# A change to a kernel

A Trainium2 kernel in raw Bass. Each change is traced through the code before it is run; then its result is given, and at the end why.

## The inputs

From the reference program:

~~~python
D_MODEL = 2048
BATCH = 1
SEQ = 256
DEPTH = 2
N_MIXERS = 4
WIDTH = D_MODEL
EPS = 1e-6
CONV_WIDTH = 31
HG_HEAD_DIM = 128
HG_HEADS = WIDTH // HG_HEAD_DIM
HG_CHUNK = 64
DA_HEAD_DIM = 128
DA_HEADS = WIDTH // (2 * DA_HEAD_DIM)
DA_V_DIM = 2 * DA_HEAD_DIM
ROPE_THETA = 500000.0
ROPE_DIM = DA_HEAD_DIM // 4
Q_BLOCK = 128
FN_GROUPS = 8
FN_GROUP_DIM = WIDTH // FN_GROUPS
N_CONV = len(range(0, DEPTH, N_MIXERS))
N_HGRN = len(range(1, DEPTH, N_MIXERS))
N_DIFF = len(range(2, DEPTH, N_MIXERS))
N_FNET = len(range(3, DEPTH, N_MIXERS))
DEPTH_2 = 1
MEM_LEN = 256
NEG = -1e30
BIG = 1e30
NSA_HEADS = 8
NSA_KV_HEADS = 2
NSA_GROUP = NSA_HEADS // NSA_KV_HEADS
NSA_DK = 128
NSA_DV = 128
CMP_LEN = 32
CMP_STRIDE = 16
CMP_HIDDEN = 256
SEL_BLOCK = 64
SEL_TOP = 16
WINDOW = 512
NSA_QBLOCK = 64
GLA_HEADS = 4
GLA_DK = 128
GLA_DV = 256
GLA_GATE_RANK = 16
GLA_GATE_NORM = 16.0
GLA_CHUNK = 64
D_MIX = NSA_HEADS * NSA_DV + GLA_HEADS * GLA_DV
MEM_HEADS = 4
MEM_DH = 128
def setup_inputs(seed=0):
    out = dict(first_inputs(seed))
    for name, value in second_inputs(seed + 1).items():
        if name != "x":
            out[name + "_2"] = value
    return out
def setup_inputs(seed=0):
    import zlib
    import numpy as np
    out = dict(_drawn_inputs(seed))
    spreads = {}
    factors = {'conv_norm': 3.038,
     'conv_ln_g': 3.765,
     'conv_ln_b': 4.4,
     'hgrn_o_norm': 4.997,
     'b_nsa_gate_2': 3.002,
     'g_q_2': 3.324,
     'g_kc_2': 8.0,
     'g_ks_2': 6.338,
     'g_kw_2': 6.245,
     'g_nsa_out_2': 3.0,
     'b_gk_2': 4.192,
     'g_gla_out_2': 3.59,
     'g_cross_2': 8.0,
     'g_mem_2': 8.0,
     'g_cq_2': 8.0,
     'g_ck_2': 8.0,
     'g_ffn_2': 8.0}
    for name, (base, spread) in spreads.items():
        noise = np.random.default_rng([zlib.crc32(name.encode()), seed]).standard_normal(out[name].shape)
        drawn = base * np.exp(spread * noise) if base else spread * noise
        out[name] = jnp.asarray(drawn.astype(out[name].dtype))
    for name, factor in factors.items():
        out[name] = (out[name] * factor).astype(out[name].dtype)
    return out
~~~

## The kernel

This version passes the check below. Parts that the changes do not touch are left out, as marked.

~~~python
from contextlib import ExitStack
import concourse.bass as bass
from concourse import mybir
import numpy as np
import math
F32 = mybir.dt.float32
F32R = mybir.dt.float32r
ACT = mybir.ActivationFunctionType
ALU = mybir.AluOpType
AX_X = mybir.AxisListType.X
P = 128
T = 256
D = 2048
# ... lines 14 to 27 left out
MEMH = 4
# ... lines 29 to 34 left out
C_MIXB = C_MIXA + 21
C_MEM = C_MIXB + 32
# ... lines 37 to 49 left out
R_MIXB = R_MIXA + 13
R_MEM = R_MIXB + 32
# ... lines 52 to 101 left out
    put("keep", np.tile(np.concatenate([(t % CH != 0), (t % CH != CH - 1)]).astype(float), (P, 1)))
# ... lines 103 to 144 left out
def wait(eng, sem, at):
    v = at.v if isinstance(at, At) else at
    if isinstance(v, int) and v <= 0:
        return
    eng.wait_ge(sem, v)
# ... lines 150 to 156 left out
    def wait(self, n):
        wait(self.eng, self.sem, At(self.base + n, self.per, self.i))
# ... lines 159 to 162 left out
def build(nc, x_in, mem_in, stream, vectors, constants, out):
    with ExitStack() as ctx:
# ... lines 165 to 179 left out
        class Layout:
            def __init__(self, at):
                self.at = at
            def __call__(self, name, shape, dt=F32):
                t = nc.alloc_sbuf_tensor_at(name, shape, dt, offset=self.at)
                size = 4
                for s in shape[1:]:
                    size *= s
                self.at += -(-size // 32) * 32
                assert self.at <= nc.sbuf_usable_end, (name, self.at)
                return t
        WORK = -(-nc.sbuf_base // 32) * 32
        at = Layout(WORK)
        RAW = at("RAW", [P, RING, CW])
        at = Layout(WORK)
        LO = at("LO", [P, RING, CW], F32R)
        WORK = at.at
        at = Layout(WORK)
        HN = at("HN", [P, 2, GRP, T])
        AFTER_HN = at.at
        at = Layout(WORK)
# ... lines 201 to 213 left out
        at = Layout(HXB_AT)
# ... lines 215 to 217 left out
        A = [ctx.enter_context(nc.psum_tensor(f"A{n}", [P, 512], F32)) for n in range(6)]
# ... lines 219 to 232 left out
        def vec(name, a=0, rows=P):
            if isinstance(a, At):
                a = a.v
            if isinstance(a, int):
                return VEC[0:rows, V_AT[name] + a:V_AT[name] + a + 1]
            return VEC[0:rows, bass.ds(a + V_AT[name], 1)]
# ... lines 239 to 241 left out
        def split_hi(act, c):
            if isinstance(c.v, int) and c.v >= C_END:
                return
            act.wait_ge(raw_ready[c.slot(RING)], (c.turn(RING) + 1).times(16).v)
            wait(act, mm_done, c - 3)
            nc.scalar.activation(HI[:, c.slot(RING), :], RAW[:, c.slot(RING), :], ACT.Copy).then_inc(hi_ready, 1)
        def split_lo(dve, c):
            if isinstance(c.v, int) and c.v >= C_END:
                return
            wait(dve, hi_ready, c + 1)
            nc.vector.tensor_tensor(LO[:, c.slot(RING), :], RAW[:, c.slot(RING), :],
                                    HI[:, c.slot(RING), :].bitcast(F32), ALU.subtract).then_inc(lo_ready, 1)
# ... lines 254 to 266 left out
        def product3(res, c, at, both, k, first, last, shared=False):
# ... lines 268 to 284 left out
        def gemm(pe, c, r, kt=KT, operand=None, paired=True, last_ready=None, within=None):
# ... lines 286 to 338 left out
        def evict(dve, c, r, out, rows=P):
            wait(dve, mm_done, c + 1)
            nc.vector.tensor_reduce(out, G[0:rows, r.slot(NG), :].rearrange("p (h t) -> p t h", h=2), AX_X,
                                    ALU.add).then_inc(g_free[r.slot(NG)], 1)
# ... lines 343 to 346 left out
        def was_scaled(eng, n):
            wait(eng, scaled, n + 1)
# ... lines 349 to 354 left out
        class Norm:
# ... lines 356 to 366 left out
            def root(self, act, out=None):
                act.wait_ge(n_ss, self.sq(KT))
                nc.scalar.activation(LR[:], A[self.bank][:, 0:T], ACT.Ln, bias=EPSC, scale=1.0 / D).then_inc(n_ln, 1)
                act.wait_ge(n_ln, self.roots() + 1)
                nc.scalar.activation((RR if out is None else out)[:], LR[:], ACT.Exp, scale=-0.5).then_inc(n_rr, 1)
            def rooted(self, dve):
                dve.wait_ge(n_rr, self.roots() + 1)
            def sums(self, pe):
                mean = A[self.bank][:, 0:T]
                pe.wait_ge(n_ss, self.sq(KT - 1))
                nc.tensor.matmul(mean, ONES, LR[:], start=True, stop=False)
                pe.wait_ge(n_sq, self.sq(KT))
                nc.tensor.matmul(mean, ONES, SQ[:, (KT - 1) % 2, :], start=False, stop=True).then_inc(n_ss, 1)
            def plan(self):
                return [(0, 0, 9), self.sums, (0, 9, KT - 1), (0, KT - 1, KT), (1, 0, KT)]
        def lo_part(dve, hh, src, g, before=0):
# ... lines 383 to 413 left out
        def start_dve(dve, n):
# ... lines 415 to 420 left out
            for g in range(1, KT // GRP):
                dve.wait_ge(n_sq, GRP * (g + 1))
                wait(dve, n_ss, g - 1)
                nc.vector.tensor_tensor(SZ[:, 0:4, :], SZ[:, 0:4, :], SZ[:, 4 * g:4 * g + 4, :], ALU.add).then_inc(n_ss, 1)
            dve.wait_ge(n_ss, 3)
            nc.vector.tensor_tensor(SZ[:, 0:2, :], SZ[:, 0:2, :], SZ[:, 2:4, :], ALU.add).then_inc(n_ss, 1)
            dve.wait_ge(n_ss, 4)
            nc.vector.tensor_tensor(LR[:], SZ[:, 0, :], SZ[:, 1, :], ALU.add).then_inc(n_ss, 1)
# ... lines 429 to 454 left out
        class Project:
# ... lines 456 to 485 left out
            def act(self, act):
                def feed(r, ft):
# ... lines 488 to 490 left out
                    nc.scalar.activation(tile(self.feeds[:, :, 0, :], ft), tile(X, ft), ACT.Copy,
                                         scale=vec(self.n.gain, ft)).then_inc(n_hx, 1)
# ... lines 493 to 513 left out
            def dve(self, dve):
# ... lines 515 to 518 left out
                def tiles(i, first=False, last=False):
                    for j in range(4):
# ... lines 521 to 525 left out
                        if self.n and not (first and j == 0):
                            wait(dve, n_sq, ft + self.n.sq(0))
                            wait(dve, n_ss, ft + self.n.sq(-1))
                            nc.vector.tensor_tensor(LR[:], LR[:], SQ[:, (ft - 1).slot(2), :], ALU.add).then_inc(n_ss, 1)
                            low(ft - 1)
                        wait(dve, mm_done, c + 1)
                        nc.vector.tensor_tensor(tile(X, ft), tile(X, ft), gres(r), ALU.add).then_inc(x_half, 1)
                        wait(dve, x_half, ft + (KT * self.m + 1))
                        nc.vector.tensor_tensor(tile(X, ft), tile(X, ft), G[:, r.slot(NG), T:2 * T], ALU.add).then_inc(g_free[r.slot(NG)], 1)
# ... lines 535 to 550 left out
        cv_tap, cv_done, cv_sq, cv_sums, cv_ln, cv_rr, cv_mu, cv_t, cv_act, cv_hh, cv_pad, cv_tap0, cv_dw = (
            sem(f"cv_{s}") for s in ("tap", "done", "sq", "sums", "ln", "rr", "mu", "t", "act", "hh", "pad", "tap0", "dw"))
# ... lines 553 to 566 left out
        def conv_pe(pe):
            def project(ft, m, within=None):
                gemm(pe, conv_chunk(ft, m), conv_result(ft, m), paired=False, within=within)
            def sums(ft):
                return {8: lambda pe: conv_sums(pe, At(ft))} if ft >= 0 else None
# ... lines 572 to 599 left out
        def conv_act(act):
            def square(ft):
                wait(act, cv_done, ft + 1)
                wait(act, cv_sums, ft - 1)
                nc.scalar.activation(SC[:, ft.slot(2), :], tile(CV, ft), ACT.Square).then_inc(cv_sq, 1)
# ... lines 605 to 612 left out
            def gate(z):
                wait(act, mm_done, conv_chunk(z, 2) + 1)
                r = conv_result(z, 2)
                nc.scalar.activation(SZ[:, z, :], gres(r), ACT.Silu).then_inc(g_free[r.slot(NG)], 1)
            for ft in range(KT):
# ... lines 618 to 626 left out
                nc.scalar.activation(DW[:, ft % 2, SUMS:], vec("dw_b", ft), ACT.Copy).then_inc(cv_dw, 1)
# ... lines 628 to 667 left out
        def conv_dve(dve):
# ... lines 669 to 677 left out
            for ft in range(KT):
# ... lines 679 to 695 left out
                nc.vector.tensor_tensor(CV[:, ft, :], accs[0], joined, ALU.add).then_inc(cv_done, 1)
# ... lines 697 to 753 left out
        def conv_pool(pool):
            def add(ft):
# ... lines 756 to 762 left out
                if ft:
                    nc.gpsimd.tensor_tensor(CQ, CQ, SC[:, ft % 2, :], ALU.add).then_inc(cv_sums, 1)
# ... lines 765 to 771 left out
        at = Layout(WORK)
# ... lines 773 to 819 left out
        def hgrn_pe(pe):
            def between(p):
                wait(pe, hg_ke, p + 1)
                wait(pe, hg_sx, p)
                for tt in range(2):
                    nc.tensor.matmul(A[1][:, tt * P:(tt + 1) * P], keys(tt),
                                     two(QS, query_block(0, 2 * tt + 1), query_block(1, 2 * tt)), start=True, stop=True)
                nc.tensor.matmul(A[1][:, 2 * P:3 * P], keys(2),
                                 two(QS, query_block(0, 2), QUERY_FAR[0]), start=True, stop=True)
                nc.tensor.matmul(A[1][:, 3 * P:4 * P], keys(3),
                                 two(QS, QUERY_FAR[1], query_block(1, 1)), start=True, stop=True).then_inc(hg_off, 1)
            def output(p):
                wait(pe, hg_sm, p.times(2) + 2)
                wait(pe, hg_sx, p + 1)
                wait(pe, hg_vt, p + 1)
                wait(pe, hg_og, p)
                for tt in range(2):
                    mm = nc.tensor.matmul(A[5][:, 0:T], VT[:, tt, :], SMB[:, tt * T:(tt + 1) * T], start=(tt == 0), stop=(tt == 1))
                mm.then_inc(hg_o, 1)
            def sums(p):
                wait(pe, hg_sq, p + 1)
                wait(pe, hg_vt, p + 1)
                nc.tensor.matmul(A[4][:, T:2 * T], ONES, SQ[:, 0, :], start=True, stop=True).then_inc(hg_ss, 1)
# ... lines 843 to 877 left out
        def hgrn_act(act):
            def gate(p):
                was_scaled(act, head_scaled(p, 4))
                wait(act, hg_y, p)
                nc.scalar.activation(SZH[:], ZG[:], ACT.Sigmoid).then_inc(hg_sc, 1)
            def between(p):
                wait(act, hg_off, p + 1)
                wait(act, hg_o, p)
                near = A[1][:, 0:T].rearrange("p (t m) -> p t m", t=2)
                nc.scalar.activation(SMB[:, P:3 * P], A[1][:, T:2 * T], ACT.Copy)
                nc.scalar.activation(SMB_OWN[0:CH, :, CH:P], near[0:CH, :, 0:CH], ACT.Copy)
                nc.scalar.activation(SMB_OWN[CH:P, :, 0:CH], near[CH:P, :, CH:P], ACT.Copy).then_inc(hg_sx, 1)
            def square(p):
                wait(act, hg_o, p + 1)
                wait(act, hg_ss, p)
                nc.scalar.activation(SQ[:, 0, :], A[5][:, 0:T], ACT.Square).then_inc(hg_sq, 1)
            def root(p):
                wait(act, hg_ss, p + 1)
                wait(act, hg_rr, p)
                nc.scalar.activation(LR[:], A[4][:, T:2 * T], ACT.Ln, bias=EPSC, scale=1.0 / P).then_inc(hg_ln, 1)
                wait(act, hg_ln, p + 1)
                wait(act, hg_og, p)
                nc.scalar.activation(RR[:], LR[:], ACT.Exp, scale=-0.5).then_inc(hg_rr, 1)
# ... lines 901 to 945 left out
            gate(last)
            between(last)
            high(last - 1)
            split_hi(act, At(C_HGO + 2))
            act.preload_act_table_set("natural_log_exp_and_others")
            square(last)
            root(last)
            high(last)
        def hgrn_dve(dve):
# ... lines 955 to 962 left out
            def both_ways(p):
                wait(dve, hg_sm, p.times(2) + 1)
                nc.vector.tensor_tensor(SMB_OWN[0:CH, :, 0:CH], SM[0:CH, 0, :, 0:CH], SM[0:CH, 1, :, 0:CH], ALU.add)
                nc.vector.tensor_tensor(SMB_OWN[CH:P, :, CH:P], SM[CH:P, 0, :, CH:P], SM[CH:P, 1, :, CH:P], ALU.add).then_inc(hg_sm, 1)
            def gate(p):
                wait(dve, hg_sc, p + 1)
                was_scaled(dve, head_scaled(p, 4))
                nc.vector.tensor_tensor(ZG[:], ZG[:], SZH[:], ALU.mult).then_inc(hg_zg, 1)
            def result(h, m, out):
                evict_scaled(dve, head_chunk(h, m), head_result(h, m), out)
            def ends(p):
# ... lines 974 to 992 left out
            def sums(h):
                for d in range(2):
                    wait(dve, hg_lf, h.times(2) + 1 + d)
                    wait(dve, hg_exp, h.times(3))
                    keep = con("keep", d * T, (d + 1) * T)
                    rev = (lambda v: v) if d == 0 else (lambda v: v[:, ::-1])
                    nc.vector.tensor_tensor_scan(rev(BC[:, d, :]), rev(keep), rev(LF[:, d, :]), 0.0, ALU.mult, ALU.add).then_inc(hg_d, 1)
                for d in range(2):
                    wait(dve, hg_d, h.times(4) + 1 + d)
                    b = BC[:, d, :].rearrange("p (c n) -> p c n", c=NCH)
                    m = b[:, :, mid(d):mid(d) + 1].broadcast_to([P, NCH, CH])
                    nc.vector.tensor_tensor(DB[:, d, :].rearrange("p (c n) -> p c n", c=NCH), b, m, ALU.subtract).then_inc(hg_d, 1)
            def decayed(h):
                was_scaled(dve, head_scaled(h, 2))
                wait(dve, hg_exp, h.times(3) + 3)
                wait(dve, hg_s, h)
                nc.vector.tensor_tensor(QT[:], QC[:].unsqueeze(1).broadcast_to([P, 2, T]), EQ[:], ALU.mult)
                for d in range(2):
                    v = h.v
                    one = OML[:, d, v:v + 1] if isinstance(v, int) else OML[:, d, bass.ds(v, 1)]
                    ins = nc.vector.scalar_tensor_tensor(KD[:, d, :], SA[:, d, :], one, EK[:, d, :], ALU.mult, ALU.mult)
                ins.then_inc(hg_qt, 1)
            def finish(p):
                wait(dve, hg_rr, p + 1)
                nc.vector.scalar_tensor_tensor(OG[:], A[5][:, 0:T], vec("o_norm"), RR[:], ALU.mult, ALU.mult).then_inc(hg_og, 1)
# ... lines 1018 to 1023 left out
            def head(h, p, pp):
                c = head_chunk(h, 0)
                split_lo(dve, c + 2)
# ... lines 1027 to 1036 left out
                if p:
                    ends(p)
                split_lo(dve, c + 3)
                if p:
                    gate(p)
                result(h, 1, SA[:, 1, :])
                split_lo(dve, c + 4)
# ... lines 1044 to 1047 left out
                split_lo(dve, c + 5)
                sums(h)
                wait(dve, hg_tr, h)
                result(h, 3, VF[:])
                split_lo(dve, c + 6)
                decayed(h)
# ... lines 1054 to 1058 left out
            ends(last)
# ... lines 1060 to 1064 left out
            gate(last)
            low(last - 1)
            split_lo(dve, At(C_HGO + 2))
# ... lines 1068 to 1083 left out
        at = Layout(AFTER_HN)
        YN = at("YN", [P, 8, T])
        OTH_AT = at.at
        OTH = at("OTH", [P, 24, T])
# ... lines 1088 to 1095 left out
        QCN = at("QCN", [P, T])
        QN = at("QN", [P, T])
        LO2 = at("LO2", [P, T])
        RO = at("RO", [P, T])
        MX = at("MX", [P, 2, 3])
        NM = at("NM", [P, 2, 3])
# ... lines 1102 to 1107 stand in the diff
        at = Layout(nc.sbuf_usable_end // 32 * 32 - 2 * T * 4)
        AL = at("AL", [P, T])
        RM = at("RM", [P, T])
        at = Layout(nc.sbuf_usable_end // 32 * 32 - (2 + KT) * T * 4)
        MB = at("MB", [P, KT, T])
        at = Layout(OTH_AT)
# ... lines 1114 to 1118 left out
        assert at.at <= AFTER_OTH
        at = Layout(AFTER_HN)
        VF4 = at("VF4", [P, 4, T])
        GF = at("GF", [P, T])
        at = Layout(WORK)
# ... lines 1124 to 1126 left out
        assert at.at <= AFTER_HN
# ... lines 1128 to 1131 left out
        norm_mem = Norm("g_mem", H_MEM, C_MEM - 1, 5)
# ... lines 1133 to 1143 left out
        def mixa_pe(pe):
            for n, name in enumerate(MIXA):
# ... lines 1146 to 1150 left out
                elif name[0] not in "KV":
                    gemm(pe, c, mixa_result(name))
                else:
# ... lines 1154 to 1156 left out
                    for pos in range(8):
                        w = slice(2 * pos * P, (2 * pos + 2) * P)
# ... lines 1159 to 1172 left out
                if name == "V1":
                    pe.wait_ge(mx_hs, 1)
                    for m in range(2):
                        mm = nc.tensor.matmul(A[4][:, 0:2 * N_CMP], vecs("ck2", m * P, P), HS[:, 0, m, :], start=(m == 0), stop=(m == 1))
# ... lines 1177 to 1184 left out
        def mixa_tail_pe(pe):
            pe.wait_ge(mx_hs, 2)
            for head in range(2):
                for m in range(2):
                    mm = nc.tensor.matmul(A[5][0:N_CMP, head * P:(head + 1) * P], HS[:, 1, m, head * N_CMP:(head + 1) * N_CMP],
                                          vecs("cv2", m * P, P), start=(m == 0), stop=(m == 1))
            mm.then_inc(mx_c2, 1)
            was_scaled(pe, mixa_scaled("vw1"))
# ... lines 1193 to 1202 left out
        def vecs(name, a, n, rows=slice(0, P)):
            return VEC[rows, V_AT[name] + a:V_AT[name] + a + n]
        def mixa_act(act):
# ... lines 1206 to 1208 left out
            for n, name in enumerate(MIXA):
                c = At(C_MIXA + n)
                split_hi(act, c + 2)
                if n == 0:
                    norm_mix.root(act, RS)
# ... lines 1214 to 1217 left out
                if name == "kw0":
                    act.preload_act_table_set("silu_and_others")
# ... lines 1220 to 1236 left out
                if name in ("V1", "gate"):
                    kv = int(name == "gate")
                    act.wait_ge(mx_ht, 2 * kv + 2)
                    nc.scalar.activation(HS[:, kv], A[2 * kv + 1][:, 0:64].rearrange("p (m n) -> p m n", m=2)[:, :, 0:2 * N_CMP],
                                         ACT.Silu).then_inc(mx_hs, 1)
# ... lines 1242 to 1246 left out
                if name == "kw1":
                    for n4, t in enumerate(("ks0", "ks1", "kw0", "kw1")):
                        was_scaled(act, mixa_scaled(t))
                        wait(act, mx_kss, n4)
                        nc.scalar.activation(SQ[:, n4 % 2, :], KN[:, n4, :], ACT.Square).then_inc(mx_ksq, 1)
            split_hi(act, At(C_MIXB + 2))
            was_scaled(act, mixa_scaled("gate"))
            nc.scalar.activation(GF[0:24, :], AL[0:24, :], ACT.Sigmoid, bias=vec("b_gate", 0, 24)).then_inc(mx_gf, 1)
            act.preload_act_table_set("natural_log_exp_and_others")
# ... lines 1256 to 1263 left out
        def mixa_dve(dve):
# ... lines 1265 to 1267 left out
            def window(kv, head):
# ... lines 1269 to 1274 left out
                nc.vector.tensor_tensor(BT[:, head], view, pe_, ALU.add).then_inc(mx_bt, 1)
# ... lines 1276 to 1279 left out
            for n, name in enumerate(MIXA):
# ... lines 1281 to 1298 left out
                if name in adds_after:
# ... lines 1300 to 1303 left out
                    nc.vector.tensor_tensor(HN[:, 0], HN[:, 0], HN[:, 1], ALU.add).then_inc(mx_ms, 1)
                    if g == 3:
                        for n2 in (2, 1):
                            dve.wait_ge(mx_ms, 5 - n2)
                            nc.vector.tensor_tensor(HN[:, 0, 0:n2], HN[:, 0, 0:n2], HN[:, 0, n2:2 * n2], ALU.add).then_inc(mx_ms, 1)
            evict_scaled(dve, mixa_chunk("gate"), mixa_result("gate"), AL[:])
        def mixa_tail_dve(dve):
# ... lines 1311 to 1321 left out
            nc.vector.scalar_tensor_tensor(KC[:], KCR[:, 0, :], vec("g_kc"), KCR[:, 1, :], ALU.mult, ALU.mult).then_inc(mx_kn, 1)
# ... lines 1323 to 1335 left out
        def mixb_scaled(j, m):
            return j.times(4) + (SCALED_MIX + len(results) + m)
        def mixb_pe(pe):
# ... lines 1339 to 1348 left out
            def values(p, kvh):
# ... lines 1350 to 1357 left out
                nc.tensor.matmul(o, VW[:, 2 + kvh, 0, :], PTW[:, 0:T], start=False, stop=True).then_inc(ns_o, 1)
            def sum_q(j):
                wait(pe, ns_sqq, j + 1)
                wait(pe, ns_lo, j - 1)
# ... lines 1362 to 1377 left out
            def head(j, p, kvh, kvp):
                gemm(pe, mixb_chunk(j, 0), mixb_result(j, 0))
# ... lines 1380 to 1383 left out
                gemm(pe, mixb_chunk(j, 1), mixb_result(j, 1))
# ... lines 1385 to 1389 left out
                gemm(pe, mixb_chunk(j, 2), mixb_result(j, 2))
# ... lines 1391 to 1397 left out
                gemm(pe, mixb_chunk(j, 3), mixb_result(j, 3))
# ... lines 1399 to 1405 left out
        def mixb_act(act):
            def turned(p):
                wait(act, ns_tr, p + 1)
                wait(act, ns_o, p)
                nc.scalar.activation(PTS[:], A[2][:, 0:384], ACT.Copy)
                nc.scalar.activation(PTC[0:N_CMP, 0:P], A[2][0:N_CMP, 384:512], ACT.Copy).then_inc(ns_pta, 1)
            def square_o(p):
                wait(act, ns_o, p + 1)
                nc.scalar.activation(SQ[:, 1, :], A[5][:, 0:T], ACT.Square).then_inc(ns_sqo, 1)
            def root(src, ln, lbuf, rr, rbuf, n, bias):
                nc.scalar.activation(lbuf, src, ACT.Ln, bias=EPSC, scale=1.0 / P).then_inc(ln, 1)
                wait(act, ln, n + 1)
                nc.scalar.activation(rbuf, lbuf, ACT.Exp, scale=-0.5, bias=bias).then_inc(rr, 1)
            def root_o(p):
                wait(act, ns_sso, p + 1)
                wait(act, ns_y, p)
                root(A[4][:, T:2 * T], ns_lo, LO2[:], ns_ro, RO[:], p, 0.0)
            def head(j, p):
                c = mixb_chunk(j, 0)
                if p:
                    split_hi(act, c + 2)
                split_hi(act, c + 3)
                was_scaled(act, mixb_scaled(j, 0))
# ... lines 1429 to 1432 left out
                split_hi(act, c + 4)
                wait(act, ns_ssq, j + 1)
                wait(act, ns_rq, j)
                root(A[4][:, 0:T], ns_lq, LR[:], ns_rq, RR[:], j, con("lnsc"))
                if p:
                    square_o(p)
                split_hi(act, c + 5)
# ... lines 1440 to 1443 left out
                for tt in range(2):
                    n = P * (tt + 1)
                    for b, w in enumerate((slice(512, 512 + N_CMP), slice(0, n), slice(n, 2 * n))):
# ... lines 1447 to 1453 left out
        def mixb_dve(dve):
            def other(j, m):
                evict_scaled(dve, mixb_chunk(j, m), mixb_result(j, m), tile(OTH, j.times(3) + (m - 1)))
            def turned(p):
                wait(dve, ns_tr, p + 1)
                wait(dve, ns_o, p)
                nc.vector.tensor_copy(PTW[:], A[3][:, 0:384])
                nc.vector.tensor_copy(PTC[0:N_CMP, P:T], A[3][0:N_CMP, 384:512]).then_inc(ns_ptd, 1)
            def finish(p):
                wait(dve, ns_ro, p + 1)
                nc.vector.scalar_tensor_tensor(tile(YN, p), A[5][:, 0:T], vec("g_nsa"), RO[:], ALU.mult, ALU.mult).then_inc(ns_y, 1)
            def softmax(j, st):
# ... lines 1466 to 1468 left out
                for tt in range(2):
                    n2 = 2 * P * (tt + 1)
                    nc.vector.scalar_tensor_tensor(PB[:, tt, 0:n2], con(f"dist{tt}"), slope, A[tt][:, 0:n2], ALU.mult, ALU.add)
                    k = st.done(nc.vector.scalar_tensor_tensor(PB[:, tt, 512:512 + N_CMP], con("distc", 16 * tt, 16 * tt + N_CMP), slope,
                                                               A[0][:, T + 16 * tt:T + 16 * tt + N_CMP], ALU.mult, ALU.add))
# ... lines 1474 to 1480 left out
            def weigh(j, st):
# ... lines 1482 to 1487 left out
                for tt in range(2):
                    n = P * (tt + 1)
                    for b, w in enumerate((slice(512, 512 + N_CMP), slice(0, n), slice(n, 2 * n))):
                        ins = nc.vector.tensor_scalar(PB[:, tt, w], PB[:, tt, w], CF[:, tt, b:b + 1], None, ALU.mult)
                ins.then_inc(ns_p, 1)
            def head(j, p, st):
                c = mixb_chunk(j, 0)
                split_lo(dve, c + 2)
                if p:
                    other(p, 3)
                    split_lo(dve, c + 3)
# ... lines 1499 to 1502 left out
                else:
                    mixa_tail_dve(dve)
                    dve.wait_ge(mx_mr, 2)
                    split_lo(dve, c + 3)
                split_lo(dve, c + 4)
# ... lines 1508 to 1510 left out
                nc.vector.scalar_tensor_tensor(QN[:], QCN[:], vec("g_q"), RR[:], ALU.mult, ALU.mult).then_inc(ns_qn, 1)
                for k in (2 * j.a, 2 * j.a + 1):
                    ins = nc.vector.scalar_tensor_tensor(MB[:, k, :], MB[:, k, :], vec("g_mem", k), RM[:], ALU.mult, ALU.mult)
                if j.a % 2:
                    ins.then_inc(n_hn, 1)
                split_lo(dve, c + 5)
# ... lines 1517 to 1530 left out
        at = Layout(AFTER_OTH)
        GQT = at("GQT", [P, 2, T])
        GA = at("GA", [P, T])
        GL = RM
        GB = at("GB", [P, T])
        GD = at("GD", [P, T])
        GKE = at("GKE", [P, 4, CH])
        GM = at("GM", [P, 2, NCH, 3])
# ... lines 1539 to 1546 stand in the diff
        GE = at("GE", [P, T])
        GKD = at("GKD", [P, T])
        (gl_gk, gl_t, gl_soft, gl_la, gl_sc, gl_db, gl_exp, gl_ek, gl_qt, gl_tr, gl_s, gl_ke, gl_vt, gl_sm, gl_off,
         gl_sx, gl_o, gl_sq, gl_ss, gl_lr, gl_rr, gl_og, gl_y, gl_r, mk_sq, mk_ss, mk_ln, mk_rr, mk_ck, mk_tr) = (
            sem(s) for s in ("gl_gk gl_t gl_soft gl_la gl_sc gl_db gl_exp gl_ek gl_qt gl_tr gl_s gl_ke gl_vt gl_sm gl_off "
                             "gl_sx gl_o gl_sq gl_ss gl_lr gl_rr gl_og gl_y gl_r mk_sq mk_ss mk_ln mk_rr mk_ck mk_tr").split())
        norm_cross = Norm("g_cross", H_CROSS, C_CQ - 1, 5)
        CK = OTH[:, 0:4, :]
# ... lines 1555 to 1565 stand in the diff
                    w = slice(tt * P, (tt + 1) * P)
                    for m in range(2):
                        tr = nc.tensor.transpose(A[2][:, (2 * tt + m) * P:(2 * tt + m + 1) * P], OTH[:, 8 + 2 * h + m, w], IDENT)
                tr.then_inc(gl_tr, 1)
                for tt in range(2):
                    w = slice(tt * P, (tt + 1) * P)
                    mm = nc.tensor.matmul(A[0][:, w], GKD[:, w], GQT[:, h % 2, w], start=True, stop=True)
                mm.then_inc(gl_s, 1)
            def between(h):
                wait(pe, gl_ke, h + 1)
                wait(pe, gl_sx, h)
                for tt in range(2):
                    nc.tensor.matmul(A[3][0:CH, tt * CH:(tt + 1) * CH], GKE[:, tt, :], GQS[:, tt, :], start=True, stop=True)
                nc.tensor.matmul(A[3][:, P:2 * P], GKE[:, 2:4, :].rearrange("p c n -> p (c n)"),
                                 GQS[:, 2:4, :].rearrange("p c n -> p (c n)"), start=True, stop=True).then_inc(gl_off, 1)
            def output(h):
                wait(pe, gl_sm, h + 1)
                wait(pe, gl_sx, h + 1)
                wait(pe, gl_vt, h + 1)
                wait(pe, gl_og, h)
                for m in range(2):
                    nc.tensor.matmul(A[5][:, m * T:(m + 1) * T], GVT[:, 0, m, :], GSM[:, 0:2, :].rearrange("p a n -> p (a n)"),
                                     start=True, stop=False)
                    mm = nc.tensor.matmul(A[5][:, m * T + P:(m + 1) * T], GVT[:, 1, m, :], GSM[:, 2, :], start=False, stop=True)
                mm.then_inc(gl_o, 1)
            def sums(h):
                wait(pe, gl_sq, h + 1)
                wait(pe, gl_rr, h)
                for m in range(2):
                    mm = nc.tensor.matmul(A[1][:, T:2 * T], ONES, SQ[:, m, :], start=(m == 0), stop=(m == 1))
                mm.then_inc(gl_ss, 1)
            pe.wait_ge(ns_nm, 8)
# ... lines 1598 to 1616 stand in the diff
            wait(pe, gl_rr, MEMH)
            for h in range(MEMH):
                mm = nc.tensor.matmul(A[h // 2][:, (h % 2) * T:(h % 2 + 1) * T], ONES, CL[:, h, :], start=True, stop=True)
            mm.then_inc(mk_ss, 1)
            for h in range(MEMH):
                for tt in range(2):
# ... lines 1623 to 1625 left out
        def gla_act(act):
            def gates(h):
                wait(act, gl_t, h + 1)
                wait(act, gl_la, h)
                nc.scalar.activation(GL[:], GA[:], ACT.Abs).then_inc(gl_soft, 1)
# ... lines 1631 to 1634 left out
            def decays(h):
                wait(act, gl_db, h + 1)
                wait(act, gl_ke, h - 1)
                b = GB[:].rearrange("p (c n) -> p c n", c=NCH)
                d = GD[:].rearrange("p (c n) -> p c n", c=NCH)
                nc.scalar.activation(GE[:], GD[:], ACT.Exp, scale=1.0 / 16)
                nc.scalar.activation(GM[:, h % 2, :, 0:2], b[:, :, CH // 2 - 1::CH // 2], ACT.Exp, scale=1.0 / 16)
                nc.scalar.activation(GM[:, h % 2, :, 2:3], d[:, :, CH - 1:CH], ACT.Exp, scale=1.0 / 16).then_inc(gl_exp, 1)
                wait(act, gl_exp, h + 1)
                nc.scalar.activation(GD[:], GD[:], ACT.Exp, scale=-1.0 / 16).then_inc(gl_ek, 1)
            def between(h):
                wait(act, gl_off, h + 1)
                wait(act, gl_o, h)
                nc.scalar.activation(GSM[:, 1, :], A[3][:, P:2 * P], ACT.Copy)
                nc.scalar.activation(GSM[0:CH, 0::2, CH:P], A[3][0:CH, 0:P].rearrange("p (t n) -> p t n", t=2), ACT.Copy).then_inc(gl_sx, 1)
            def square(h):
                wait(act, gl_o, h + 1)
                wait(act, gl_ss, h)
                nc.scalar.activation(SQ[:], A[5][:].rearrange("p (m t) -> p m t", m=2), ACT.Square).then_inc(gl_sq, 1)
            def root(h):
                wait(act, gl_ss, h + 1)
                wait(act, gl_og, h)
                nc.scalar.activation(LR[:], A[1][:, T:2 * T], ACT.Ln, bias=EPSC, scale=1.0 / T).then_inc(gl_lr, 1)
                wait(act, gl_lr, h + 1)
                nc.scalar.activation(RR[:], LR[:], ACT.Exp, scale=-0.5).then_inc(gl_rr, 1)
            act.wait_ge(n_hn, norm_mem.hn(KT // GRP))
            act.wait_ge(mm_done, C_MEM)
            for g in range(KT // GRP):
                nc.scalar.activation(HH[:, g * GRP:(g + 1) * GRP, :], MB[:, g * GRP:(g + 1) * GRP, :], ACT.Copy).then_inc(n_hh, 1)
            turned, square_o, root_o = last_act
            turned()
            split_hi(act, At(C_MEM + 2))
            gates(0)
# ... lines 1668 to 1673 stand in the diff
                    split_hi(act, At(C_MEM + 2 * h + 2))
                wait(act, gl_tr, h + 1)
# ... lines 1676 to 1700 stand in the diff
            wait(act, gl_tr, MEMH)
            nc.scalar.activation(CL, CK, ACT.Square).then_inc(mk_sq, 1)
            for g in range(2, KT // GRP):
                high_mix(g)
        def high_mix(g):
            if g == 0:
                nc.scalar.wait_ge(mm_done, C_MIXO)
            if g == 2:
                nc.scalar.wait_ge(gl_y, 2 * MEMH)
# ... lines 1710 to 1717 left out
        def mix_source(g):
            return YN[:, g * GRP:(g + 1) * GRP, :] if g < 2 else OTH[:, 8 + g * GRP:8 + (g + 1) * GRP, :]
        def gla_dve(dve):
            def keep(h, m):
                wait(dve, gl_qt, h + 1)
                evict(dve, At(C_MEM + 2 * h + m), At(R_MEM + 2 * h + m), OTH[:, 4 * m + h, :])
# ... lines 1724 to 1730 stand in the diff
                wait(dve, gl_la, h + 1)
                wait(dve, gl_exp, h)
                nc.vector.tensor_tensor_scan(GB[:], con("keep", 0, T), GA[:], 0.0, ALU.mult, ALU.add).then_inc(gl_sc, 1)
                wait(dve, gl_sc, h + 1)
                wait(dve, gl_qt, h)
                b = GB[:].rearrange("p (c n) -> p c n", c=NCH)
                nc.vector.tensor_tensor(GD[:].rearrange("p (c n) -> p c n", c=NCH), b,
                                        b[:, :, CH // 2 - 1:CH // 2].broadcast_to([P, NCH, CH]), ALU.subtract).then_inc(gl_db, 1)
            def decayed(h):
                wait(dve, gl_ek, h + 1)
                wait(dve, gl_s, h)
                nc.vector.scalar_tensor_tensor(GQT[:, h % 2, :], OTH[:, h, :], ATT_SCALE, GE[:], ALU.mult, ALU.mult)
                nc.vector.tensor_tensor(GKD[:], OTH[:, 4 + h, :], GD[:], ALU.mult).then_inc(gl_qt, 1)
            def masked(h):
                wait(dve, gl_s, h + 1)
                wait(dve, gl_o, h)
                for rows, w in ((slice(0, CH), CH), (slice(CH, P), P)):
# ... lines 1748 to 1750 left out
                ins.then_inc(gl_sm, 1)
            def ends(h):
# ... lines 1753 to 1763 left out
            def rooted(h):
                wait(dve, gl_rr, h + 1)
                wait(dve, gl_y, 2 * h)
                for m in range(2):
                    ins = nc.vector.scalar_tensor_tensor(GO[:, m, :], A[5][:, m * T:(m + 1) * T], vec("g_gla", m), RR[:], ALU.mult, ALU.mult)
                ins.then_inc(gl_og, 1)
            def finish(h):
                wait(dve, gl_og, h + 1)
                for m in range(2):
                    r = OTH[:, 16 + 2 * h + m, :]
                    nc.vector.tensor_tensor(r, r, GO[:, m, :], ALU.mult).then_inc(gl_y, 1)
# ... lines 1775 to 1779 left out
            last_turned()
            mem_low(1)
            gates(0)
            mem_low(2)
            mem_low(3)
            decays(0)
# ... lines 1786 to 1810 stand in the diff
                lo_part(dve, n_hh, mix_source(g), g, norm_mem.hn(KT // GRP))
            rooted(MEMH - 1)
            finish(MEMH - 1)
            for g in range(2, KT // GRP):
                lo_part(dve, n_hh, mix_source(g), g, norm_mem.hn(KT // GRP))
        def memory_dve(dve):
# ... lines 1817 to 1820 left out
            for h in range(MEMH):
                nc.vector.scalar_tensor_tensor(CK[:, h, :], CK[:, h, :], vec("g_ck"), CL[:, h, :], ALU.mult, ALU.mult).then_inc(mk_ck, 1)
        mix_out = Project(C_MIXO, R_MIXO, norm_cross, H_MIXY, aside=(memory_pe, memory_act, memory_dve), feeds=HXB)
        at = Layout(AFTER_HN)
        QX = at("QX", [P, MEMH, T])
        LX = at("LX", [P, MEMH, T])
        at = Layout(OTH_AT + 16 * T * 4)
# ... lines 1828 to 1833 left out
        assert at.at <= HXB_AT, at.at
# ... lines 1835 to 1842 left out
        def cross_pe(pe):
# ... lines 1844 to 1866 left out
            def sums(h):
                wait(pe, cr_sq, h + 1)
                nc.tensor.matmul(A[h // 2][:, (h % 2) * T:(h % 2 + 1) * T], ONES, SQ[:, h % 2, :], start=True, stop=True).then_inc(cr_ss, 1)
            def output(cc, k0, k1):
                c = At(C_CO + cc)
                if k0 == 0:
                    wait(pe, lo_ready, c + 1)
                for k in range(k0, k1):
                    for f in range(4):
                        mm = product3(out_halves(cc, f // 2)[:, (f % 2) * T:(f % 2 + 1) * T], c, f * 4 + k, HX, k,
                                      k == 0 and f % 2 == 0, k == 3, shared=True)
                if k1 == 4:
                    mm.then_inc(mm_done, 1)
            gemm_ahead(pe, At(C_CQ), At(R_CQ), H_CROSS, norm_cross.plan(), HXB)
            def both_sums(pe):
                sums(0)
                sums(1)
            gemm(pe, At(C_CQ + 2), At(R_CQ + 2), operand=HXB, within={7: both_sums})
            def first_scores(pe):
                pe.wait_ge(mk_ck, MEMH)
                scores(0)
            gemm(pe, At(C_CQ + 3), At(R_CQ + 3), operand=HXB,
                 within={3: first_scores, 6: lambda pe: scores(1), 10: lambda pe: sums(2), 14: lambda pe: turn(0)})
            turn(1)
            values(0)
            sums(3)
# ... lines 1893 to 1896 left out
            output(0, 0, 1)
            scores(2)
            scores(3)
            output(0, 1, 2)
# ... lines 1901 to 1904 left out
            output(1, 0, 2)
            values(3)
            pe.wait_ge(h_ready, H_CO + 2)
            output(0, 2, 3)
            output(1, 2, 3)
            pe.wait_ge(h_ready, H_CO + 3)
            output(0, 3, 4)
            output(1, 3, 4)
            pe.wait_ge(cr_pt, 4)
            output(2, 0, 4)
            sums_x(0)
            pe.wait_ge(cr_x, 4)
            output(3, 0, 4)
            sums_x(1)
            parts[0].plan = [(0, 0, 8), lambda pe: sums_x(2), (0, 8, 12), (1, 0, 4), lambda pe: sums_x(3), (1, 4, 8), (0, 12, 16), (1, 8, 16)]
        def cross_act(act):
# ... lines 1921 to 1928 left out
            def square(h):
                was_scaled(act, At(SCALED_X + h))
                wait(act, cr_ss, h - 1)
                nc.scalar.activation(SQ[:, h % 2, :], QX[:, h, :], ACT.Square).then_inc(cr_sq, 1)
# ... lines 1933 to 1946 left out
            split_hi(act, At(C_CQ + 2))
            norm_cross.root(act, RS)
            split_hi(act, At(C_CQ + 3))
            square(0)
            square(1)
            logs(0)
            roots(0)
            split_hi(act, At(C_CO))
            square(2)
            split_hi(act, At(C_CO + 1))
# ... lines 1957 to 1959 left out
            square(3)
# ... lines 1961 to 1965 left out
            split_hi(act, At(C_CO + 2))
# ... lines 1967 to 1973 left out
            for cc in range(4):
# ... lines 1975 to 1977 left out
                for ft in range(GRP * cc, GRP * (cc + 1)):
                    nc.scalar.activation(HBH[:, ft, :], X[:, ft, :], ACT.Copy, scale=vec(norm_ff.gain, ft)).then_inc(n_hx, 1)
                if cc < 2:
                    split_hi(act, At(C_FF + cc))
        def cross_dve(dve):
            def normed(h):
                dve.wait_ge(cr_rr, h // 2 + 1)
                nc.vector.scalar_tensor_tensor(QX[:, h, :], QX[:, h, :], vec("g_cq"), LX[:, h, :], ALU.mult, ALU.mult).then_inc(cr_qn, 1)
# ... lines 1986 to 2038 left out
            for cc in range(4):
                wait(dve, mm_done, C_CO + cc + 1)
                for b in range(2):
                    x = X[:, 4 * cc + 2 * b:4 * cc + 2 * b + 2, :]
                    nc.vector.tensor_tensor(x, x, out_halves(cc, b).rearrange("p (a t) -> p a t", a=2), ALU.add).then_inc(cr_x, 1)
# ... lines 2044 to 2046 left out
        at = Layout(AFTER_HN)
# ... lines 2048 to 2056 left out
        class Part:
# ... lines 2058 to 2076 left out
            def act(self, act):
# ... lines 2078 to 2080 left out
                def pair(k, first):
# ... lines 2082 to 2090 left out
                    nc.scalar.activation(SF[:, k.slot(2), :], FG[:, k.slot(2), :], ACT.Silu).then_inc(ff_silu, 1)
# ... lines 2092 to 2212 left out
def _stream(g):
# ... lines 2214 to 2229 left out
    at = np.cumsum([0, 1024, 256, 256, 256, 256, 256, 256, 24, 512, 512, 1024, 16, 1024])
    part = {n: w[:, a:b] for n, a, b in zip(
        ["q", "kc", "vc", "ks", "vs", "kw", "vw", "gate", "ql", "kl", "vl", "al", "rl"], at, at[1:])}
    gate = np.zeros((D, P), np.float32)
# ... lines 2234 to 2303 left out
~~~

## The check

Each version is built for the chip and then run in the instruction-level simulator with its race detector on. The run must end, and the outputs must be finite and agree with the reference within bounds. A version can fail by a data race, a semaphore race, a deadlock, NaN or inf, wrong values, a read of memory that it has not written, or a refusal by the build. The simulator fills memory that was never written with NaN and refuses most reads of bytes that still belong to an earlier tile. The race detector takes semaphore waits and drains, with what follows from them, as order. Queue order serves between TensorE's matmuls and transposes, except in the row-tile case below; on another engine it does not order a compute instruction's write after an earlier compute instruction's read, whatever the distance. It also counts as data races, when nothing orders them, two engines on one PSUM bank and 32-partition quadrant, reads included; two matmuls from different row tiles of one tiling mode into one bank and quadrant; and two Pool instructions in which different Q7 cores both read or both write the same 16 partitions, the cores being counted from each operand's start partition. A wait on an engine's compute instruction covers its earlier compute instructions. Most reads of SBUF or PSUM bytes last written under another tensor's name are refused, padding included.

## Change 1, to the kernel above

~~~diff
--- before.py
+++ after.py
@@ -1102,6 +1102,7 @@
         SL = at("SL", [P, 2, 3])
         RC = at("RC", [P, 2, 3])
         CF = at("CF", [P, 2, 3])
+        HS_AT = at.at
         HS = at("HS", [P, 2, 2, 2 * N_CMP])
         HT = at("HT", [P, 2, 2 * P])
         assert at.at <= nc.sbuf_usable_end // 32 * 32 - (2 + KT) * T * 4, at.at
@@ -1539,8 +1540,10 @@
         at.at += 2 * T * 4
         GVT = at("GVT", [P, 2, 2, P])
         GSM = at("GSM", [P, 3, P])
+        GO = at("GO", [P, 2, T])
+        assert at.at <= HS_AT, at.at
+        at = Layout(HS_AT)
         GQS = at("GQS", [P, 4, CH])
-        GO = at("GO", [P, 2, T])
         MEM_END = nc.sbuf_usable_end // 32 * 32 - 2 * T * 4
         assert at.at <= MEM_END - 2 * T * 4, at.at
         at = Layout(MEM_END - 2 * T * 4)
@@ -1555,11 +1558,14 @@
         CVR = OTH[:, 4:8, :]
         CVT = OTH[:, 8:12, :].rearrange("p h (t m) -> p h t m", t=2)
         CL = OTH[:, 12:16, :]
+        def gate_sum(h):
+            return A[4][:, 0:T] if h else A[0][:, T:2 * T]
         def gla_pe(pe):
             def gate(h):
+                if h == 1:
+                    pe.wait_ge(ns_lo, 8)
                 wait(pe, gl_t, h)
-                wait(pe, gl_sm, h)
-                nc.tensor.matmul(A[0][:, T:2 * T], vecs("gk2", h * P, P, slice(32, 48)), AL[32:48, :], start=True, stop=True).then_inc(gl_gk, 1)
+                nc.tensor.matmul(gate_sum(h), vecs("gk2", h * P, P, slice(32, 48)), AL[32:48, :], start=True, stop=True).then_inc(gl_gk, 1)
             def turn(h):
                 wait(pe, gl_qt, h + 1)
                 for tt in range(2):
@@ -1598,19 +1604,19 @@
             gate(0)
             gemm_ahead(pe, At(C_MEM), At(R_MEM), H_MEM, mem_plan, HX)
             turn(0)
+            between(0)
             gate(1)
             for h in range(1, MEMH):
-                gemm(pe, At(C_MEM + 2 * h), At(R_MEM + 2 * h), within={4: lambda pe: between(0)} if h == 1 else None)
+                gemm(pe, At(C_MEM + 2 * h), At(R_MEM + 2 * h))
                 output(h - 1)
                 turn(h)
+                between(h)
                 if h + 1 < MEMH:
+                    gate(h + 1)
                     gemm(pe, At(C_MEM + 2 * h + 1), At(R_MEM + 2 * h + 1), within={6: lambda pe: sums(h - 1)})
-                    between(h)
-                    gate(h + 1)
                 else:
                     gemm(pe, At(C_MEM + 2 * h + 1), At(R_MEM + 2 * h + 1),
-                         within={3: lambda pe: between(MEMH - 1), 6: lambda pe: sums(MEMH - 2)})
-            output(MEMH - 1)
+                         within={6: lambda pe: sums(MEMH - 2), 14: lambda pe: output(MEMH - 1)})
             sums(MEMH - 1)
         def memory_pe(pe):
             wait(pe, mk_sq, 1)
@@ -1668,6 +1674,9 @@
             split_hi(act, At(C_MEM + 3))
             decays(0)
             square_o()
+            was_scaled(act, mixb_scaled(At(7), 3))
+            nc.scalar.activation(OTH[:, 16:24, :], OTH[:, 16:24, :], ACT.Silu).then_inc(gl_r, 1)
+            act.preload_act_table_set("natural_log_exp_and_others")
             root_o()
             for h in range(MEMH):
                 if h:
@@ -1676,25 +1685,18 @@
                 nc.scalar.activation(GVT[:], A[2][:].rearrange("p (t m n) -> p t m n", t=2, m=2), ACT.Copy).then_inc(gl_vt, 1)
                 if h:
                     square(h - 1)
-                    split_hi(act, At(C_MEM + 2 * h + 3))
-                    if h + 1 == MEMH:
-                        between(h)
-                    root(h - 1)
-                    if h + 1 < MEMH:
-                        between(h)
+                between(h)
                 if h + 1 < MEMH:
                     gates(h + 1)
-                    if not h:
-                        between(0)
+                if h:
+                    split_hi(act, At(C_MEM + 2 * h + 3))
                 if h + 1 < MEMH:
                     decays(h + 1)
-                if not h:
-                    was_scaled(act, mixb_scaled(At(7), 3))
-                    nc.scalar.activation(OTH[:, 16:24, :], OTH[:, 16:24, :], ACT.Silu).then_inc(gl_r, 1)
-                    act.preload_act_table_set("natural_log_exp_and_others")
+                if h:
+                    root(h - 1)
+            square(MEMH - 1)
             high_mix(0)
             high_mix(1)
-            square(MEMH - 1)
             root(MEMH - 1)
             taken(act, At(R_MEM + 2 * MEMH - 2))
             taken(act, At(R_MEM + 2 * MEMH - 1))
@@ -1724,7 +1726,7 @@
             def gates(h):
                 wait(dve, gl_gk, h + 1)
                 wait(dve, gl_sc, h)
-                nc.vector.tensor_scalar(GA[:], A[0][:, T:2 * T], vec("b_gk", h), None, ALU.add).then_inc(gl_t, 1)
+                nc.vector.tensor_scalar(GA[:], gate_sum(h), vec("b_gk", h), None, ALU.add).then_inc(gl_t, 1)
             def decays(h):
                 wait(dve, gl_soft, 3 * h + 3)
                 nc.vector.scalar_tensor_tensor(GA[:], GA[:], 0.0, GL[:], ALU.min, ALU.subtract).then_inc(gl_la, 1)
@@ -1786,25 +1788,27 @@
             split_lo(dve, At(C_MEM + 2))
             split_lo(dve, At(C_MEM + 3))
             decayed(0)
+            dve.wait_ge(ns_o, 8)
+            ends(0)
             last_finish()
-            ends(0)
             for h in range(MEMH):
                 if h:
                     split_lo(dve, At(C_MEM + 2 * h + 2))
                 keep(h, 0)
                 masked(h)
-                if h:
-                    ends(h)
-                    split_lo(dve, At(C_MEM + 2 * h + 3))
-                keep(h, 1)
                 if h + 1 < MEMH:
                     gates(h + 1)
+                    if not h:
+                        keep(h, 1)
+                    decays(h + 1)
+                if h:
+                    split_lo(dve, At(C_MEM + 2 * h + 3))
+                if h + 1 < MEMH:
+                    decayed(h + 1)
+                    ends(h + 1)
                 if h:
                     rooted(h - 1)
-                if h + 1 < MEMH:
-                    decays(h + 1)
-                    decayed(h + 1)
-                if h:
+                    keep(h, 1)
                     dve.wait_ge(gl_r, 1)
                     finish(h - 1)
             for g in range(2):
~~~

### Trace

**1. Hunks in order.**
- HS_AT is recorded before HS.
- GO moves into the place after GSM, with a new assert. GQS moves to HS_AT.
- `gate_sum`: head 0 keeps A[0][:, T:2T]; heads 1 to 3 use A[4][:, 0:T]. `gate(1)` waits ns_lo 8, and the gl_sm wait goes.
- PE: between(h) follows turn(h), then gate(h+1). output(3) goes inside the gemm of C_MEM+7.
- ACT: Silu on OTH[16:24] moves before root_o; between, gates, split_hi, decays and root are reordered; square(3) precedes high_mix.
- DVE: gates reads gate_sum; ends(0) precedes last_finish behind ns_o 8; later ends(h+1) follows decayed(h+1); keep(h,1) moves.

**2. Space.** From AFTER_OTH: GQT 2048, GA, GB, GD 3072, GKE 1024, GM 96 give 6240. The skip gives 8288, GVT 10336, GSM 11872, GO 13920. HS_AT depends on lines 1088 to 1095, which are left out, so the assert cannot be totalled. GQS takes 1024 bytes, while HS (480) and HT (2048) filled that span below MB, so the second assert has room.

**3. Do the moved buffers hit live bytes?** HS and HT were used in mixa and its tail, long before. GQS is written by ends(0) before between(0) reads it (gl_ke 1). LO2 and RO lie below HS_AT by 160 bytes for MX to CF. If the first assert holds, RO starts at 13920 - 160 - 1024 = 12736 or later, above GSM's end of 11872, so ACT's between(0), which may now precede last_finish, does not hit RO. GKE at 5120 to 6144 is also far below RO; the older readers there finish by `dve.wait_ge(ns_o, 8)` or earlier. GO may lie on LO2 or RO: rooted(0) waits gl_rr 1, which follows gl_ss 1, gl_sq 1, gl_o 1, gl_sm 1, and masked(0) stands after last_finish on DVE, itself behind ns_ro 8. That covers both the RO read and the LO2 read. GSM could touch LO2 only if HS_AT falls in a 160-byte window; the deciding lines are left out.

**4. A[4].** Does gate(1) meet root_o or root for j=7? root_o reads A[4][:, T:2T] in its Ln and increments ns_lo; gate(1) waits 8. The j=7 read of A[4][:, 0:T] is earlier on ACT, so the same wait covers it. gate(2) waits gl_t 2, the DVE read of gate(1); gate(3) waits gl_t 3. sums uses A[1], output A[5], turn A[2] and A[0], between A[3]: nobody else printed touches bank 4 here. The gate runs from partitions 32 to 48, another row tile than sum_o's full-height matmul, but ns_lo separates them by semaphore, and the Trainium skill's PSUM page asks for just that: bank access ordered by semaphore.

**5. The removed gl_sm wait.** It kept A[0] from being written while masked(h-1) read it. Now gate(h≥1) leaves A[0]; turn(h) still writes A[0][:, 0:T], but output(h-1) just before it on PE waits gl_sm h. turn(0) follows gl_qt 1, which is after DVE's gates(0) read. Bank 0 stays ordered.

**6. GKD, GKE, GQS reuse.** decayed(1) writes GKD, which ends(0) read on the same engine; queue order does not cover write after read. The chain: DVE gates(1) waits gl_gk 2, and gate(1) on PE follows between(0), which waited gl_ke 1. So ends(0) is complete. The same chain completes between(0) on PE before gl_gk 2, so ends(1) may overwrite GKE and GQS. For h=2: gates(3) waits gl_gk 4, gate(3) stands after between(2). It holds on every trip.

**7. GM, GE, GD, GA.** ACT decays(h+1) waits gl_ke h; GM alternates by h%2, so only ends(h-1) had to finish. GE is overwritten after gl_db h+2, and DVE's decays(h+1) waited gl_qt h+1, the reader of GE. That wait covers GD too. gates(h+1) waits gl_sc h+1 before GA.

**8. GVT, GSM, A[2], A[3], A[5].** GVT(h) waits gl_tr h+1, behind output(h-1) in PE order. A[2] is overwritten by turn(h) after output(h-1) waited gl_vt h. GSM writers wait gl_o h on both engines. between(0) writes A[3] after gl_ke 1, which follows last_turned on DVE. output(0) reaches A[5] after gl_sm 1, hence after last_finish's read. output(3) waits gl_og 3, rooted(2).

**9. Deadlock at the start.** PE gate(1) needs ns_lo 8: ACT root_o needs the Silu, which needs scaled (7,3). Could that eviction come after last_finish? The printed DVE code from decays(0) on holds no such call, so it lies earlier. sum_o likewise must be in the part of PE before turn(0), since nothing after it issues one. ns_o 8 is equally early. ends(0) needs neither turn(0) nor gate(1) from what is printed; its own waits are left out, and turn(0), its likeliest partner, does not wait for it.

**10. Middle trip, h=1.** PE: gemm +2 (slot from keep(0,0)), output(0), turn(1) (gl_qt 2, from DVE trip 0), between(1) (gl_ke 2, same trip), gate(2), gemm +3 (slot from keep(0,1), trip 0) with sums(0). ACT: split_hi +4, gl_tr 2, square(0), between(1), gates(2), split_hi +5, decays(2), root(0) needing gl_ss 1 from gemm +3. DVE: keep(1,0), masked(1), gates(2) (gl_gk 3), decays(2), split_lo +5, decayed(2), ends(2), rooted(0), keep(1,1). ACT's decays(2) needs gl_db 3, given before split_lo +5; split_lo +5 needs split_hi +5, issued before decays(2). No circle. gemm +5 needs keep(1,1), which needs only gl_rr 1 and chunk +3.

**11. Last trip, h=3.** gemm +7 takes the slot of keep(2,1). At position 6 sums(2) needs gl_sq 3, given by ACT after gl_tr 4; it gives gl_ss 3. ACT between(3), split_hi +9 (mm_done C_MEM+6), root(2) follow, giving gl_rr 3. DVE: masked(3), split_lo +9, rooted(2) gives gl_og 3; keep(3,1), which needs gemm +7, stands after it. output(3) at position 14 has gl_sm 4, gl_sx 4, gl_vt 4, gl_og 3. square(3) gets gl_o 4 before high_mix(0) waits for C_MIXO. It ends.

**12. Silu and tables.** OTH[16:24] is complete at scaled (7,3); finish waits gl_r 1. The preload of the log-exp set then serves root_o. The ScalarE page says a missing set gives garbage but that the back end loads before each activation; Silu's placement does not change values.

**13. Values.** Each head still adds the same bias to the same product; sums and outputs keep their operands. SQ's overwrite waits gl_ss h, RR's gl_og h. No arithmetic changes.

**14. Weighing.** No race or circle was found. The open points are the hidden HS_AT for the assert and a narrow GSM overlap with LO2. The riskiest new access is the gate into A[4], closed by `pe.wait_ge(ns_lo, 8)`. The forecast is a pass.

Verdict before the run: it passes the check (chance of passing: 77 in 100).

### Result

The version passed the check. It also gave the right result on a Trainium2 chip.

## Why change 1 passed

A near version read memory that it had not written, or went out of bounds:

~~~text
RuntimeError: Attempt to read data for sbuf tensor GQS_125 (id: 91) accessed memory that's potentially conflicting with
  - RO_97 (line 184, 
~~~

From that version to this one:

~~~diff
--- before.py
+++ after.py
@@ -1103,4 +1103,5 @@
         RC = at("RC", [P, 2, 3])
         CF = at("CF", [P, 2, 3])
+        HS_AT = at.at
         HS = at("HS", [P, 2, 2, 2 * N_CMP])
         HT = at("HT", [P, 2, 2 * P])
@@ -1541,4 +1542,6 @@
         GSM = at("GSM", [P, 3, P])
         GO = at("GO", [P, 2, T])
+        assert at.at <= HS_AT, at.at
+        at = Layout(HS_AT)
         GQS = at("GQS", [P, 4, CH])
         MEM_END = nc.sbuf_usable_end // 32 * 32 - 2 * T * 4
~~~

The weak point is GQS. `ends(0)` now stands before `last_finish()`, and `between(0)` comes early on TensorE. `finish` still reads `RO[:]`, and `root_o` still writes it. Bytes used by GQS while RO is live would mix the two tensors.

The line that keeps them apart is `at = Layout(HS_AT)`. GQS then lies on HS and HT, above RO, and these are read only in the earlier mixa work.

In the near version GQS follows GO, at bytes 13920 to 14944 from AFTER_OTH. Its message names a read of GQS conflicting with RO. The differing lines are exactly HS_AT, the assert and the new Layout. Likely `root_o` wrote RO between the GQS write and the read by `between(0)`; the message does not print the writer.

The rule comes from the message and the check: most reads of bytes last written under another name are refused. In the kernel before the change, GQS ended at 12896. RO is 1024 bytes and its end lies above 13920, since it met GQS in the near version, so RO starts above 12896 and the two did not overlap. This version also gave the right result on a chip; the near version has no chip run shown.

The trace in hindsight. The forecast was right. Steps 2 and 3 decided it by placing GQS at HS_AT, above RO, but no step asked what `ends(0)` before `last_finish()` would do to GQS on RO; step 14 ranks another access as riskiest.

Step 10 is false in "needs only gl_rr 1 and chunk +3": `keep` also waits `gl_qt, h + 1`, so 2, which is given earlier in trip 0.

The doubt of steps 3 and 14 closes. RO ends at HS_AT - 160 and met GQS from 13920, so HS_AT exceeds 14080. LO2 then starts above 11872, where GSM ends, and the assert holds.

Steps 3 and 6 lean on the left-out body of `ends`, steps 9 to 11 on left-out waits and result slots.

To carry over. When a change moves a tensor's first write ahead of the last use of a neighbour, add up both byte ranges and check that the new place holds only dead names.
